# A change to a kernel

A Trainium2 kernel in raw Bass. Each change is traced through the code before it is run; then its result is given, and at the end why.

## The inputs

From the reference program:

~~~python
D_MODEL = 1024
BATCH = 1
SEQ = 256
DEPTH = 1
HEAD_DIM = 64
SB_HEADS = 4
DSA_HEADS = 4
NSA_HEADS = 4
BRANCH_WIDTH = 4 * HEAD_DIM
IDX_HEADS = 4
IDX_DIM = 64
DSA_TOPK = 256
CMP_LEN = 32
CMP_STRIDE = 16
CMP_HIDDEN = 128
SEL_LEN = 64
SEL_TOPN = 16
WINDOW = 512
N_MEM = 256
MEM_HEADS = 4
MEM_HEAD_DIM = 64
D_FF = ((8 * D_MODEL + 3 * 256 - 1) // (3 * 256)) * 256
Q_BLOCK = 128
ROPE_THETA = 10000.0
RMS_EPS = 1e-6
FORCED_SCORE = 1e4
IN_SPLITS = (
    ('q_a', SB_HEADS * HEAD_DIM), ('k_a', SB_HEADS * HEAD_DIM), ('v_a', SB_HEADS * HEAD_DIM),
    ('q_b', DSA_HEADS * HEAD_DIM), ('k_b', HEAD_DIM), ('v_b', HEAD_DIM),
    ('q_idx', IDX_HEADS * IDX_DIM), ('k_idx', IDX_DIM), ('w_idx', IDX_HEADS),
    ('q_c', NSA_HEADS * HEAD_DIM), ('k_cmp', HEAD_DIM), ('v_cmp', HEAD_DIM),
    ('k_sel', HEAD_DIM), ('v_sel', HEAD_DIM), ('k_win', HEAD_DIM), ('v_win', HEAD_DIM),
    ('g_c', NSA_HEADS * 3),
    ('g_merge', 3 * D_MODEL),
)
FOX_HEADS = 8
def setup_inputs(seed=0):
    out = dict(first_inputs(seed))
    for name, value in second_inputs(seed + 1).items():
        if name != "x":
            out[name + "_2"] = value
    return out
def setup_inputs(seed=0):
    import zlib
    import numpy as np
    out = dict(_drawn_inputs(seed))
    spreads = {}
    factors = {'cmp_pos_k': 8.0,
     'cmp_pos_v': 3.814,
     'norm_mem_q': 8.0,
     'norm_mem_kv': 6.516,
     'q_norm_gain_2': 8.0,
     'k_norm_gain_2': 8.0,
     'fox_out_gain_2': 8.0,
     'ret_out_gain_2': 8.0}
    for name, (base, spread) in spreads.items():
        noise = np.random.default_rng([zlib.crc32(name.encode()), seed]).standard_normal(out[name].shape)
        drawn = base * np.exp(spread * noise) if base else spread * noise
        out[name] = __import__('jax').numpy.asarray(drawn.astype(out[name].dtype))
    for name, factor in factors.items():
        out[name] = (out[name] * factor).astype(out[name].dtype)
    return out
~~~

## The kernel

This version passes the check below. Parts that the changes do not touch are left out, as marked.

~~~python
from contextlib import ExitStack
import numpy as np
import concourse.bass as bass
from concourse import mybir
F32 = mybir.dt.float32
F32R = mybir.dt.float32r
ALU = mybir.AluOpType
ACT = mybir.ActivationFunctionType
X = mybir.AxisListType.X
P = 128
T = 256
NT = T // P
# ... lines 13 to 73 left out
def plan():
# ... lines 75 to 82 left out
    for i in range(2, 16):
        blocks += [("mlp_in", i), ("mlp_out", i - 2)]
    blocks += [("mlp_out", 14), ("mlp_out", 15)]
# ... lines 86 to 105 left out
    def block(*b, evac_now=True, ahead=True, hidden_first=False, between=None):
# ... lines 107 to 120 left out
        if evac_now and b[0] not in ("up", "out", "mem_o", "ffn_out", "out2", "mlp_out"):
# ... lines 122 to 290 left out
    for i in range(1, 11):
# ... lines 292 to 302 left out
        if i == 8:
            add("ada_bias", 0, 12)
            add("mod", 0)
# ... lines 306 to 313 left out
    after = {0: [], 1: [("rope2", 0)], 2: [("diag", 4)], 3: [("rstd_row", 4), ("rope2", 1)],
             4: [("turn_ret", 0), ("turn_ret", 1)],
             5: [("turn_ret", 2), ("turn_ret", 3), ("forget",), ("final_norm",)],
             6: [("log_f",), ("fox_square", 0)], 7: [("forget_sum",), ("fox_norm", 0)],
             8: [("fox_square", 1), ("ret_scores", 0), ("ret_scores", 1)],
             9: [("fox_norm", 1)],
# ... lines 320 to 333 left out
    steps([("turn_p", 20), ("turn_p", 21), ("scores", 22), ("scores", 23), ("mix_scale", 0, 1), ("mix_tanh", 0),
           ("mix_gate", 0, 0), ("ada_bias", 12, 20), ("mod", 1)])
# ... lines 336 to 355 left out
    rounds(where["mlp_out", 0])
    add("rstd_row", 6)
    split(where["mlp_out", 0])
# ... lines 359 to 361 left out
    for i in range(2, 16):
# ... lines 363 to 370 left out
        rounds(where["mlp_out", i - 1])
        if i > 2:
            evac(where["mlp_in", i])
        block("mlp_out", i - 2)
# ... lines 375 to 381 left out
    block("mlp_out", 14)
    block("mlp_out", 15)
# ... lines 384 to 422 left out
def weight_stream(w):
# ... lines 424 to 434 left out
    of = dict(
# ... lines 436 to 443 left out
        mlp_out=lambda j: whole_rows(w["w_mlp_out_2"][0], j), ada=ada,
# ... lines 445 to 451 left out
def two_blocks_kernel(nc, d, stream, consts_dram, out_dram):
    parts, blocks, where, raw_order = plan()
    table = [step for part in parts.values() for step in part]
    with ExitStack() as ctx:
        names = {}
        def sb(stack, name, shape, dt=F32):
            return stack.enter_context(nc.sbuf_tensor("sb_" + name, shape, dt))
        def sem(name):
            if name not in names:
                names[name] = ctx.enter_context(nc.semaphore(name))
            return names[name]
# ... lines 463 to 470 left out
        mod = sb(ctx, "mod", [P, 48])
# ... lines 472 to 528 left out
        banks = [ctx.enter_context(nc.psum_tensor(f"bank{b}", [P, 512], F32)) for b in range(8)]
# ... lines 530 to 559 left out
        def shaped(flat, what, s=None):
            kind = what[0]
            if kind in ("up", "out", "ffn_out", "out2", "mlp_out", "mem_o"):
# ... lines 563 to 579 left out
        lease, uses, fills = {}, [0] * 8, [0] * 8
        turn_of = {"stream": 0, "score": 0, "turn": 0}
        POOL = {"stream": (0, 1), "score": (4, 5), "turn": (6, 7)}
        def wait_filled(eng, key):
            b, n, _ = lease[key]
            eng.wait_ge(filled[b], n)
            return banks[b]
        def free(ins, key):
            return ins.then_inc(freed[lease[key][0]], 1)
        def wait_evacuated(eng, key):
            b, _, n = lease[key]
            eng.wait_ge(freed[b], n)
# ... lines 592 to 621 left out
        def _(pe):
            def claim(key, bank):
# ... lines 624 to 629 left out
                lease[key] = (bank, fills[bank] + 1, uses[bank])
                stay_warm(banks[bank], IDLE.get(key, 0))
                return banks[bank]
            def stay_warm(ps, n):
                for _ in range(n):
                    nc.tensor.matmul(ps[:, 0:P], ones[:, :], ones[:, :], start=True, stop=True)
            def fill(ins, key):
                b = lease[key][0]
                fills[b] += 1
                ins.then_inc(filled[b], 1)
            pe.wait_ge(sem("ones_set"), 1)
            def product(out, terms):
                n = len(terms)
                for i, (a_hi, a_lo, b_hi, b_lo) in enumerate(terms):
                    nc.tensor.matmul(out, a_hi, b_hi, start=(i == 0), stop=False)
                    nc.tensor.matmul(out, a_hi, b_lo, start=False, stop=False)
                    last = nc.tensor.matmul(out, a_lo, b_hi, start=False, stop=(i == n - 1))
                return last
            def step(outs, k, pairs, opens=(0,)):
                for i, (out, (a_hi, a_lo), (b_hi, b_lo)) in enumerate(zip(outs, *pairs)):
                    nc.tensor.matmul(out, a_hi, b_hi, start=(k == 0 and i in opens), stop=False,
                                     skip_group_check=True)
                    nc.tensor.matmul(out, a_hi, b_lo, start=False, stop=False, skip_group_check=True)
                    last = nc.tensor.matmul(out, a_lo, b_hi, start=False, stop=(k == KD - 1), skip_group_check=True)
                return last
            def weights(s):
                if s >= 2:
                    pe.wait_ge(sem("lo_ready"), s)
                w = blocks[s]
                return shaped(place(hi, s), w, s), shaped(place(lo, s), w, s)
            def half(n, cut):
                return range(n) if cut is None else range(n // 2 * cut, n // 2 * (cut + 1))
            def by_token(s, key, bank, x_hi, x_lo, n, ready=None, cut=None):
                ps = banks[lease[key][0]] if cut else claim(key, bank)
                w_hi, w_lo = weights(s)
                if ready is not None:
                    for k in half(KD, cut):
                        ready(k)
                        last = step([ps[:, t * n:t * n + n] for t in range(NT)], k, (
                            [(x_hi[:, k, t * P:t * P + P], x_lo[:, k, t * P:t * P + P]) for t in range(NT)],
                            [(w_hi[:, k, :], w_lo[:, k, :])] * NT))
                    return last
                for t in half(NT, cut):
                    tok = slice(t * P, t * P + P)
                    last = product(ps[:, t * n:t * n + n], [
                        (x_hi[:, k, tok], x_lo[:, k, tok], w_hi[:, k, :], w_lo[:, k, :]) for k in range(KD)])
                return last
            def by_feature(s, key, bank, x_hi, x_lo, ready=None, cut=None, wide=0):
                ps = banks[lease[key][0]] if cut else claim(key, bank)
                w_hi, w_lo = weights(s)
                if ready is not None:
                    for k in half(KD, cut):
                        ready(k)
                        last = step([ps[:, m * T:m * T + T] for m in range(2)], k, (
                            [(w_hi[:, k, m * P:m * P + P], w_lo[:, k, m * P:m * P + P]) for m in range(2)],
                            [(x_hi[:, k, :], x_lo[:, k, :])] * 2))
                    return last
                if wide:
                    f = slice(0, P)
                    rows = [x[:, :, :].rearrange("p k t -> p (k t)") for x in (x_hi, x_lo)]
                    for k in range(KD):
                        n = T + 2 if k < wide else T
                        step([ps[:, 0:n]], k, ([(w_hi[:, k, f], w_lo[:, k, f])], [[x[:, k * T:k * T + n] for x in rows]]))
                for m in range(1, 2) if wide else half(2, cut):
                    f = slice(m * P, m * P + P)
                    last = product(ps[:, m * T:m * T + T], [
                        (w_hi[:, k, f], w_lo[:, k, f], x_hi[:, k, :], x_lo[:, k, :]) for k in range(KD)])
                return last
            def accumulate(s, cut, group, x_hi, x_lo, k0, first, last_one):
                w_hi, w_lo = weights(s)
                def bank_of(c):
                    return OUT2_BANK[c] if group == "out2" else c
                for c in half(4, cut):
                    key = (group, c)
                    ps = claim(key, bank_of(c)) if first and key not in lease else banks[bank_of(c)]
                    for m in range(2):
                        f = slice((2 * c + m) * P, (2 * c + m + 1) * P)
                        out = ps[:, m * T:m * T + T]
                        for k in range(2):
                            x1, x2 = x_hi[:, k0 + k, :], x_lo[:, k0 + k, :]
                            nc.tensor.matmul(out, w_hi[:, k, f], x1, start=(first and k == m == 0), stop=False,
                                             skip_group_check=True)
# ... lines 712 to 717 stand in the diff
            def take(s, cut=None):
                kind, j = blocks[s][0], blocks[s][-1]
                key = ("block", s)
                if kind == "proj2" and PROJ2_BLOCKS[j][0] == FF:
                    ps = claim(key, "stream")
                    w_hi, w_lo = weights(s)
                    last = product(ps[0:FH, 0:T], [
                        (w_hi[:, k, :], w_lo[:, k, :], u_hi[:, k, :], u_lo[:, k, :]) for k in range(KD)])
                elif kind == "proj" and j == 8:
                    ps = claim(key, "stream")
                    w_hi, w_lo = weights(s)
                    last = product(ps[0:TAIL, 0:T], [
                        (w_hi[:, k, :], w_lo[:, k, :], u_hi[:, k, :], u_lo[:, k, :]) for k in range(KD)])
                elif kind in ("proj", "proj2"):
                    n = 0 if kind == "proj" else 5
                    bank = j if kind == "proj" and j < 4 else j + 1 if kind == "proj2" and j < 3 else "stream"
                    ready = half_of_first if s == 1 else split_of(n) if j == (kind == "proj2") else None
                    if kind == "proj" and j < 2:
                        last = by_feature(s, key, bank, u_hi, u_lo, ready)
                    else:
                        last = by_token(s, key, bank, u_hi, u_lo, width(s), ready, cut)
                elif kind == "gate":
                    last = by_feature(s, key, "stream", u_hi, u_lo, None, cut)
                elif kind == "mem_k":
                    last = by_feature(s, key, "score", mem_t_hi, mem_t_lo, split_of(1))
                elif kind == "mem_q":
                    last = by_feature(s, key, 1, u_hi, u_lo, split_of(2), cut)
                elif kind == "ffn_in":
                    last = by_feature(s, key, j if j < 2 else "score", u_hi, u_lo, split_of(3) if j == 0 else None, cut, 7 if j in (2, 4, 7) else 0)
                elif kind == "mlp_in":
                    return mlp_in(s, j, cut)
                elif kind == "up":
                    return up(s, j, cut)
                else:
                    if kind == "out":
                        if j == 0:
                            claim((kind, 0), 0)
                        pe.wait_ge(sem("merged_split"), j + 1)
                        args = (merged_hi, merged_lo, 2 * j, j == 0, j == 3)
                    elif kind == "out2":
                        wait_evacuated(pe, ("turn_mixed", j))
                        part = mixed[:, int(j < 2)]
                        args = (part[:, 0], part[:, 1], 2 * (j % 2), j == 2, j == 1)
                    elif kind == "mem_o":
                        claim((kind, 0), 0)
                        for t in range(NT):
                            wait_evacuated(pe, ("turn_mem", t))
                        args = (mem_t_hi, mem_t_lo, 0, True, True)
                    else:
                        n = 11 if kind == "ffn_out" else 16
                        pe.wait_ge(sem("hidden_ready"), 2 * j + 2 if kind == "ffn_out" else 22 + j + 1)
                        args = (hid_hi, hid_lo, 2 * (j % 2), j == 0, j == n - 1)
                    last, key = accumulate(s, cut, kind, *args)
                    if not args[4] and cut != 0:
                        used_at[s] = ("block_used", sum(x[0] == "block_used" for x in used_at.values()) + 1)
                        last.then_inc(sem("block_used"), 1)
                        return
                if cut == 0:
                    return
                fill(last, key)
                used_at[s] = (key,)
                used_at[PROJ2_0] = (("shift", 5),)
            def mlp_in(s, j, cut):
                if j >= RAW_MLP:
                    if j == RAW_MLP:
                        pe.wait_ge(sem("u6_lo"), KD)
                    key = ("block", s)
                    last = by_feature(s, key, MLP_BANK[3 * (j % 2)][0], u_hi, u_lo, None, cut,
                                      7 if j in (6, 9) else 0)
                    if cut != 0:
                        fill(last, key)
                        used_at[s] = (key,)
                    return
                w_hi, w_lo = weights(s)
                keys = [("mlp", j, m) for m in range(2)]
                if j == 0:
                    outs = [claim(keys[m], MLP_BANK[0][m]) for m in range(2)]
                    pe.wait_ge(sem("shift_lo"), KD + 1)
                    for k in range(KD):
                        pe.wait_ge(sem("raw6_lo"), k + 1)
# ... lines 798 to 812 left out
            def mem_v(i):
# ... lines 814 to 817 left out
                ps = banks[0]
# ... lines 819 to 874 left out
            def ssq_cols(n, c=None):
                ps = banks[lease["ssq_cols", n][0]] if c else claim(("ssq_cols", n), "turn")
# ... lines 877 to 939 left out
            def pv_stick(hd):
# ... lines 941 to 945 left out
                o0 = banks[O_BANK[0]][:, HD * hd:HD * hd + HD]
                o1 = banks[O_BANK[0]][:, HD * (4 + hd):HD * (4 + hd) + HD]
# ... lines 948 to 973 left out
            def cmp_product(i, part):
                key = ("cmp_hidden", i)
                w = shaped(raw_ready(pe, ("cmp_w1", i)), ("cmp_w1", i))
                ps = banks[lease[key][0]] if part else claim(key, "turn")
# ... lines 978 to 1054 left out
            def pv(u):
# ... lines 1056 to 1058 left out
                if ("o", g) not in lease:
# ... lines 1060 to 1065 left out
                for m in range(2):
                    at = HD * {"b": 4 * t + 2 * i + m, "c": 2 * i + m, "mem": 4 * t + 2 * i + m, "fox": 2 * i + m}[kind]
                    for kt in range(keys):
# ... lines 1069 to 1074 left out
                        last = nc.tensor.matmul(banks[O_BANK[g]][:, at:at + HD], p, v,
# ... lines 1076 to 1135 left out
            def ret_pv(hd):
# ... lines 1137 to 1142 left out
                o0, o1 = (banks[O_BANK[8 + t]][:, RD * hd:RD * hd + RD] for t in range(NT))
# ... lines 1144 to 1163 left out
        def _(act):
# ... lines 1165 to 1253 left out
            def shift(i):
                act.wait_ge(sem("mod_ready"), i + 1)
                if i:
                    nc.scalar.copy(wide_hi[:, :, T:T + 2], mod[:, 24:32].unsqueeze(2).broadcast_to([P, KD, 2])) \
                        .then_inc(sem("shift_hi"), 1)
                for k in range(0 if i else KD):
                    nc.scalar.activation(shift_hi[:, k, :], ones[:, :], ACT.Copy, scale=mod[:, k:k + 1]) \
# ... lines 1261 to 1264 left out
            def u_norm(n, k):
                act.wait_ge(sem(f"u{n}_scaled"), k + 1)
                at = 24 * (n - 5) + k
                nc.scalar.activation(u_hi[:, k, :], scaled[:, k % 4, :], ACT.Identity, bias=mod[:, at:at + 1]) \
# ... lines 1269 to 1422 left out
        def _(dve):
# ... lines 1424 to 1428 left out
            tt, ts, stt = nc.vector.tensor_tensor, nc.vector.tensor_scalar, nc.vector.scalar_tensor_tensor
# ... lines 1430 to 1489 left out
            def hidden(s):
# ... lines 1491 to 1499 left out
                elif kind == "mlp_in":
# ... lines 1501 to 1509 left out
                    if j >= 2:
                        wait_used(dve, where["mlp_out", j - 2])
# ... lines 1512 to 1523 left out
            def u_split(n, c):
# ... lines 1525 to 1527 left out
                for k in (2 * c, 2 * c + 1):
                    dve.wait_ge(sem(part + "_hi"), k + 1)
                    up, dst = u_of(n)
                    stt(dst[:, k, :], source_of(n)[:, k, :], gain_col(n, k), f32(up[:, k, :]), ALU.mult,
                        ALU.subtract).then_inc(sem(part + "_lo"), 1)
            def shift(i):
                if i:
                    dve.wait_ge(sem("shift_hi"), KD + 1)
                    tt(wide_lo[:, :, T:T + 2], mod[:, 24:32].unsqueeze(2).broadcast_to([P, KD, 2]),
                       f32(wide_hi[:, :, T:T + 2]), ALU.subtract).then_inc(sem("shift_lo"), 1)
                for k in range(0 if i else KD):
                    dve.wait_ge(sem("shift_hi"), k + 1)
                    stt(shift_lo[:, k, :], ones[:, :], mod[:, k:k + 1], f32(shift_hi[:, k, :]), ALU.mult,
                        ALU.subtract).then_inc(sem("shift_lo"), 1)
            def evac_raw(n):
# ... lines 1543 to 1546 left out
                for t in range(NT):
                    last = stt(proj2[:, t, c:c + 256], ps[:, t * T:t * T + T], rstd[:, 5, t:t + 1],
# ... lines 1549 to 1558 left out
            def rstd_of(n):
                key = ("ssq_cols", n)
                ps = wait_filled(dve, key)
                if n == 5:
                    s = ps[:, 0:2 * NT].rearrange("p (t w) -> p w t", w=2)
                    link(ts(mean_square[:, 4, :], s[:, 0, :], 1.0 / D, EPS, ALU.mult, ALU.add))
                    ins = stt(mean_square[:, 5, :], mean_square[:, 4, :], EPS, s[:, 1, :], ALU.mult, ALU.add)
# ... lines 1566 to 1574 left out
            def u_norm(n, k):
# ... lines 1576 to 1584 left out
                stt(u_lo[:, k, :], scaled[:, k % 4, :], mod[:, at:at + 1], f32(u_hi[:, k, :]), ALU.add,
                    ALU.subtract).then_inc(sem(f"u{n}_lo"), 1)
            def u_scale(n, k):
# ... lines 1588 to 1594 left out
                stt(scaled[:, k % 4, :], h[:, k, :], root, rstd_bc[:, ROW_SLOT[n], :], ALU.mult, ALU.mult) \
                    .then_inc(sem(f"u{n}_scaled"), 1)
            turned = [0]
            def wait_turn_hi(key):
                turned[0] += 1
                dve.wait_ge(sem("turn_hi"), turned[0])
                return banks[lease[key][0]]
# ... lines 1602 to 1616 left out
            def weigh_cols():
                gain = cols[:, COL_AT["norm_final"]:COL_AT["norm_final"] + KD]
                nc.vector.memset(weigh[:, :, 0], 1.0)
                link(stt(weigh[:, :, 1], gain, 1.0 / D, gain, ALU.mult, ALU.mult))
# ... lines 1621 to 1644 left out
            def stick(hd):
# ... lines 1646 to 1652 left out
                free(stt(z, ps[:, 0:3 * P], SCALE, cst("strict"), ALU.mult, ALU.add), ("stick", hd))
                wait_evacuated(dve, ("stick", hd))
                nc.vector.engine_nop().then_inc(sem("stick_masked"), 1)
                for i in range(2 if b else 0):
                    dve.wait_ge(sem("log_ready"), hd + i)
                    stt(prob_t[:, i, 0:3 * P], masked[:, i, 0:3 * P], 0.0, prob[:, i, 0:3 * P], ALU.max, ALU.add) \
                        .then_inc(sem("softplus_ready"), 1)
            def suffix(hd):
# ... lines 1661 to 1663 left out
                stt(z, ps[:, 0:3 * P], -1.0, z, ALU.mult, ALU.add).then_inc(sem("stick_summed"), 1)
# ... lines 1665 to 1715 left out
            def cmp_hid():
# ... lines 1717 to 1720 left out
                link(stt(hid_t[:, :, 0:NC], hid_t[:, :, 0:NC], 1.0, hid_x[:, :, 0:NC], ALU.add, ALU.mult))
# ... lines 1722 to 1724 left out
            def cmp_scores():
# ... lines 1726 to 1728 left out
                for t in range(NT):
                    mask = cst("cmpneg")[:, t * NC:t * NC + NC].unsqueeze(1).broadcast_to([P, 4, NC])
                    last = stt(cmp_s[:, t, :, :], src[:, t, :, 0:NC], SCALE, mask, ALU.mult, ALU.add)
# ... lines 1732 to 1754 left out
            def scores(u):
# ... lines 1756 to 1772 left out
                free(stt(dst, src, 1.0 if kind == "fox" else SCALE, mask.unsqueeze(1).broadcast_to([P, 2, n]),
# ... lines 1774 to 1792 left out
                    dve.wait_ge(sem("exp_done"), EXP_ORDER[u] + 1)
                    free(nc.vector.engine_nop(), ("scores", u))
            def o_mem_(t):
                dve.wait_ge(sem("pv_done"), 18 + 2 * t)
                r = rden[:, 12:16, :].rearrange("p u s -> p (u s)")
                if t == 0:
                    for u in (14, 15):
                        free(nc.vector.engine_nop(), ("scores", u))
                    inverse_den(12, 4)
                key = ("o", GROUP["mem"](t))
                free(o_tile(o_mem[:, t, :], banks[lease[key][0]], r, t), key)
            def o_group(g):
                key = ("o", g)
                if g == 1:
                    ps = wait_filled(dve, key)
                    for t in range(NT):
                        last = tt(o_rows[:, t, 512:768].rearrange("p (h c) -> p h c", h=4),
                                  ps[:, t * 256:t * 256 + 256].rearrange("p (h c) -> p h c", h=4),
                                  over(cmp_d[:, 4 * t:4 * t + 4], HD), ALU.mult)
                    free(last, key)
                    return
                done = {0: 4, 3: 8, 4: 12, 2: 16, 8: 24, 6: 28, 7: 32}[g]
                dve.wait_ge(sem("pv_done"), done)
                if g in (0, 2, 8):
                    ps = banks[O_BANK[g]]
                if g == 0:
                    free(ts(o_rows[:, :, 0:256], ps[:, :].rearrange("p (t c) -> p t c", t=NT), 0.5, None, ALU.mult),
                         key)
                elif g in (3, 4):
                    t = g - 3
                    r = inverse_den(4 + 4 * t, 4)
                    link(tt(rden[:, 4 + 4 * t:8 + 4 * t, :], rden[:, 4 + 4 * t:8 + 4 * t, :],
                            gate_c[:, t, :, 1:3], ALU.mult))
                    x = spare.rearrange("p (m c) -> p m c", c=HD)
                    free(tt(x, banks[O_BANK[g]][:, :].rearrange("p (m c) -> p m c", c=HD), over(r, HD), ALU.mult),
                         key)
                    wait_evacuated(dve, key)
                    x = spare.rearrange("p (h s c) -> p h s c", h=4, s=2)
                    dst = o_rows[:, t, 512:768].rearrange("p (h c) -> p h c", h=4)
                    link(tt(dst, dst, x[:, :, 0, :], ALU.add))
                    tt(dst, dst, x[:, :, 1, :], ALU.add).then_inc(sem("branch_c_done"), 1)
                    dve.wait_ge(sem("branch_c_done"), t + 1)
                elif g == 2:
                    r = inverse_den(0, 4)
                    link(ts(r, r, 0.5, None, ALU.mult))
                    for t in range(NT):
                        last = o_tile(o_rows[:, t, 256:512], ps, r, t)
                    free(last, key)
                elif g in (6, 7):
                    t = g - 6
                    if t == 0:
                        for c in range(8):
                            wait_evacuated(dve, ("turn_fox", c))
                    r = inverse_den(16 + 4 * t, 4)
                    free(tt(fox_out[:, t, 0:512].rearrange("p (m c) -> p m c", c=HD),
                            banks[O_BANK[g]][:, :].rearrange("p (m c) -> p m c", c=HD), over(r, HD), ALU.mult), key)
                else:
                    for t in range(NT):
                        free(nc.vector.tensor_copy(ret_rows[t], banks[O_BANK[8 + t]][:, :]), ("o", 8 + t))
            def merge(i, c):
                j = UP_ORDER[i]
                key = ("up", j, c)
                ps = wait_filled(dve, key)
                g = gates[:, 8 * j + 2 * c:8 * j + 2 * c + 2, :].rearrange("p m n -> p (m n)")
                dst = merged[:, c, :]
                x = (dst, part_of(c), part_of(c + 4))[i]
                if i == 2 and c >= 2:
                    dve.wait_ge(sem("branch_merged"), c - 1)
                dve.wait_ge(sem("gate_ready"), 4 * j + c + 1)
                free(stt(x, g, 1.0, ps[:, :], ALU.add, ALU.mult), key)
            def merge_sum(c):
                wait_evacuated(dve, ("up", UP_ORDER[2], c))
                dve.wait_ge(sem("branch_merged"), c + 1)
                dst = merged[:, c, :]
                tt(dst, dst, part_of(c + 4), ALU.add).then_inc(sem("all_merged"), 1)
            def merged_lo_(c):
                dve.wait_ge(sem("merged_hi_ready"), c + 1)
                two = slice(2 * c, 2 * c + 2)
                tt(merged_lo[:, two, :].rearrange("p m n -> p (m n)"), merged[:, c, :],
                   f32(merged_hi[:, two, :].rearrange("p m n -> p (m n)")), ALU.subtract) \
# ... lines 1873 to 1878 stand in the diff
                        dve.wait_ge(sem(f"x{n}_loaded"), 16)
                x, two = ps[:, :].rearrange("p (m n) -> p m n", m=2), slice(2 * c, 2 * c + 2)
                if i < 3:
                    free(tt(h[:, two, :], h[:, two, :], x, ALU.add), key)
                    return
                for m in range(2):
                    k = 2 * c + m
                    gate = mod[:, 24 * (i - 3) + 16 + k:24 * (i - 3) + 17 + k]
                    last = stt(h[:, k, :], x[:, m, :], gate, h[:, k, :], ALU.mult, ALU.add)
                free(last, key)
            def final_norm():
                wait_evacuated(dve, ("rstd_row", 4))
                for k in range(KD):
                    at = COL_AT["norm_final"] + k
                    last = stt(h[:, k, :], h[:, k, :], cols[:, at:at + 1], rstd_bc[:, ROW_SLOT[4], :],
                               ALU.mult, ALU.mult)
                link(last)
            def ada(j):
                x = shaped(raw_ready(dve, ("ada", j)), ("ada", j))
                if j == 0:
                    dve.wait_ge(sem("c_ready"), 1)
                for m in range(2):
                    ins = stt(x[:, m, :], x[:, m, :], 1.0, c_row[:, :], ALU.mult, ALU.mult,
                              accum_out=mod[:, 2 * j + m:2 * j + m + 1])
                ins.then_inc(sem("ada_ready"), 1)
            def ada_bias(j0, j1):
                dve.wait_ge(sem("ada_ready"), j1)
                c = COL_AT["b_ada"]
                some = slice(2 * j0, 2 * j1)
                link(tt(mod[:, some], mod[:, some], cols[:, c + 2 * j0:c + 2 * j1], ALU.add))
            def modulation(i):
                new = mod[:, 24 * i + 8:24 * i + 16]
                if i == 0:
                    gain = cols[:, COL_AT["norm_final"]:COL_AT["norm_final"] + KD]
                    ins = stt(scale1[:, i, :], new, 1.0, gain, ALU.add, ALU.mult)
                else:
                    ins = ts(scale1[:, i, :], new, 1.0, None, ALU.add)
                ins.then_inc(sem("mod_ready"), 1)
                dve.wait_ge(sem("mod_ready"), i + 1)
            def squares(x, scratch, dst, n, last=True):
                link(tt(scratch, x, x, ALU.mult))
                link(nc.vector.tensor_reduce(dst, scratch.rearrange("p (h c) -> p h c", c=n), X, ALU.add))
                ins = ts(dst, dst, n * EPS, None, ALU.add)
                if last:
                    ins.then_inc(sem("head_squares"), 1)
            def fox_square(s):
                c = (FQ, FK)[s]
                wait_evacuated(dve, ("block", where["proj2", PROJ2_LAST[c]]))
                for t in range(NT):
                    squares(proj2[:, t, c:c + 512], masked[:, t, :], fstat[:, s, FH * t:FH * t + FH], HD, t == 1)
                dve.wait_ge(sem("head_squares"), s + 1)
            def fox_norm(s):
                dve.wait_ge(sem("head_rstd"), s + 1)
                dve.wait_ge(sem("gains_loaded"), 16 * 5)
                root = HD ** 0.5
                if s == 0:
                    ts(gain_q, gain_q, SCALE * root, None, ALU.mult)
                    link(ts(gain_k, gain_k, root, None, ALU.mult))
                gain = (gain_q, gain_k)[s].unsqueeze(1).broadcast_to([P, FH, HD])
                for t in range(NT):
                    x = proj2[:, t, (FQ, FK)[s]:(FQ, FK)[s] + 512].rearrange("p (h c) -> p h c", c=HD)
                    dst = aug[:, t, s, :, 0:HD]
                    link(tt(dst, x, over(fstat[:, s, FH * t:FH * t + FH], HD), ALU.mult))
                    last = tt(dst, dst, gain, ALU.mult)
                last.then_inc(sem("aug_ready"), 1)
            def forget():
                key = ("forget",)
                ps = wait_filled(dve, key)
                dve.wait_ge(sem("gains_loaded"), 16 * 5)
                free(tt(logit[:, :, :], ps[:, 0:NT * FH].rearrange("p (t h) -> p t h", t=NT),
                        b_forget.unsqueeze(1).broadcast_to([P, NT, FH]), ALU.add), key)
                wait_evacuated(dve, key)
            def log_f():
                dve.wait_ge(sem("soft_ready"), 1)
                stt(soft[:, :, :], logit[:, :, :], 0.0, soft[:, :, :], ALU.min, ALU.subtract) \
                    .then_inc(sem("log_f_ready"), 1)
                nc.vector.memset(aug[:, :, 0, :, HD], 1.0)
                nc.vector.memset(aug[:, :, 1, :, HD + 1], 1.0)
            def forget_sum():
                key = ("forget_sum",)
                ps = wait_filled(dve, key)
                x = ps[:, 0:NT * FH].rearrange("p (t h) -> p t h", t=NT)
                nc.vector.tensor_copy(aug[:, :, 0, :, HD + 1], x)
                free(ts(aug[:, :, 1, :, HD], x, -1.0, None, ALU.mult), key)
                wait_evacuated(dve, key)
                nc.vector.engine_nop().then_inc(sem("aug_ready"), 1)
            def rope2(s):
                wait_evacuated(dve, ("block", where["proj2", PROJ2_LAST[(RQ, RK)[s]]]))
                for t in range(NT):
                    x = proj2[:, t, (RQ, RK)[s]:(RQ, RK)[s] + 512].rearrange("p (h a c) -> p h a c", h=RH, a=2)
                    a, b = (masked[:, i, :].rearrange("p (h a c) -> p h a c", h=RH, a=2) for i in range(2))
                    cs, sn, ns = (cst(w)[:, 64 * t:64 * t + 64] for w in ("cos2", "sin2", "nsin2"))
# ... lines 1971 to 1989 left out
                else:
                    wait_evacuated(dve, ("o", 6 + t))
                    squares(fox_rows[t], proj2[:, t, FK:FK + 512], fstat[:, 3 + t, 0:FH], HD)
            def mix_scale(part, t):
                i = 3 + t if part else 2
                n = HD if part else RD
                dve.wait_ge(sem("head_rstd"), i + 1)
                x = fox_rows[t] if part else ret_rows[t]
                r = fstat[:, i, 0:FH] if part else fstat[:, i, RH * t:RH * t + RH]
                heads_x = x.rearrange("p (h c) -> p h c", c=n)
                link(tt(heads_x, heads_x, over(r, n), ALU.mult))
                gain = out_gain[:, 0:512] if part else out_gain[:, 512:1024]
                link(stt(x, x, 0.5 * float(np.sqrt(n)), gain, ALU.mult, ALU.mult))
            def mix_gate(part, t):
                dve.wait_ge(sem("mix_tanh"), 1 + part)
                x = fox_rows[t] if part else ret_rows[t]
                if part:
                    last = stt(x, proj2[:, t, FOG:FOG + 512], 1.0, x, ALU.add, ALU.mult)
                else:
                    th = proj2[:, t, RQ:RQ + 512]
                    link(stt(th, th, 1.0, proj2[:, t, RG:RG + 512], ALU.add, ALU.mult))
                    last = tt(x, x, th, ALU.mult)
                last.then_inc(sem("mix_done"), 1)
            run({"first_round": first_residue, "round_half": half_residue, "residue": residue, "evac": evac, "scale": scale, "hidden": hidden, "u_split": u_split,
                 "ssq_sum": ssq_sum, "rstd": rstd_of, "diag": diag_of, "u_norm": u_norm, "shift": shift,
                 "evac_raw": evac_raw, "turn_o": turn_o, "turn_mem": turn_mem,
                 "turn_mixed": turn_mixed, "weigh_cols": weigh_cols, "rope1": rope1, "stick": stick, "suffix": suffix,
                 "index": index, "topk": topk, "turn_cmp": turn_cmp, "cmp_hidden": cmp_hidden, "cmp_hid": cmp_hid,
                 "cmp_scores": cmp_scores, "gates_c": gates_c_, "turn_cmp_p": turn_cmp_p, "scores": scores, "turn_p": turn_p,
                 "o_group": o_group, "merge": merge, "merge_sum": merge_sum, "merged_lo": merged_lo_, "residual": residual,
                 "o_mem": o_mem_, "scores_read": scores_read,
                 "final_norm": final_norm, "ada": ada, "ada_bias": ada_bias, "mod": modulation,
                 "fox_square": fox_square, "fox_norm": fox_norm, "forget": forget, "log_f": log_f, "forget_sum": forget_sum,
                 "rope2": rope2, "ret_scores": ret_scores, "mix": mix, "mix_scale": mix_scale, "mix_gate": mix_gate})
        @block.sync
        def _(sp):
            def load(dst, src, signal):
                sp.dma_start(dst, src).then_inc(sem(signal) if isinstance(signal, str) else signal, 16)
            half = NCOLS + KD * T // 2
            for i, n in enumerate((slice(0, half), slice(half, NCOLS + KD * T))):
                load(hx[:, n], d["x"][:, n], f"x{i}_loaded")
                for c in (2 * i, 2 * i + 1):
                    quarter = slice(512 * c, 512 * c + 512)
                    load(raw[:, 0, quarter], stream[0, :, quarter], f"first{c}_loaded")
            for i in range(2):
                n = slice(BLOCK // 2 * i, BLOCK // 2 * (i + 1))
                load(raw[:, 1, n], stream[1, :, n], f"half{i}_loaded")
            for i, what in enumerate(raw_order):
                if i >= RAW:
                    before = raw_order[i - RAW]
                    if before == ("split", 0):
                        sp.wait_ge(sem("first_lo"), 4)
                    elif before[0] == "split":
                        sp.wait_ge(sem("lo_ready"), before[1])
                    elif before[0] == "ada":
                        sp.wait_ge(sem("ada_ready"), before[1] + 1)
                    else:
                        wait_filled(sp, ("cmp_hidden", before[1]))
                b = blocks[what[1]] if what[0] == "split" else what
                n = KD * width(what[1]) if what[0] == "split" else BLOCK
                if i >= 2:
                    load(raw[:, i % RAW, 0:n], stream[i, :, 0:n], raw_loaded[i % RAW])
                if i == 2:
                    load(const[:, 0:P], consts_dram[:, 0:P], "ident_loaded")
                if i == 5:
                    load(c_row[:, :], d["c_2"].rearrange("a c -> (a c)").partition_broadcast(P), "c_loaded")
                if i == 4:
                    load(const[:, P:DECAY_AT], consts_dram[:, P:DECAY_AT], "const_loaded")
                if b == ("out", 2):
                    sp.wait_ge(sem("branch_merged"), 4)
                    load(mem_t[:, :, :], d["mem"], "mem_loaded")
                if i == 5:
                    for m in range(2):
                        load(w2k[:, m, :], d["cmp_w2_k"][0], "w2_loaded")
                    load(w2v[:, :], d["cmp_w2_v"][0], "w2_loaded")
                if b == ("ffn_in", 7):
                    sp.wait_ge(sem("hidden_ready"), 1)
                    for dst, src in ((gain_q, d["q_norm_gain_2"][0]), (gain_k, d["k_norm_gain_2"][0]),
                                     (b_forget, d["b_forget_2"][0]),
                                     (out_gain[:, 0:512], d["fox_out_gain_2"][0].rearrange("h c -> (h c)")),
# ... lines 2070 to 2080 stand in the diff
    nc = bacc.Bacc("TRN2", target_bir_lowering=False, num_devices=1,
                   dynamic_dma_scratch_size=8192)
    arrays, d = {}, {}
    for name in SMALL:
        a = np.ascontiguousarray(inputs[name])
        arrays[f"in_{name}"] = a
        d[name] = nc.dram_tensor(f"in_{name}", a.shape, mybir.dt.from_np(a.dtype), kind="ExternalInput").ap()
    x = np.concatenate([columns_of(inputs), feature_major(inputs["x"]).reshape(P, -1)], 1)
    for name, a in (("x", x), ("mem", feature_major(inputs["mem"]))):
        arrays[f"in_{name}"] = a
        d[name] = nc.dram_tensor(f"in_{name}", a.shape, F32, kind="ExternalInput").ap()
    arrays["in_stream"] = weight_stream(inputs)
    stream = nc.dram_tensor("in_stream", arrays["in_stream"].shape, F32, kind="ExternalInput").ap()
    arrays["in_constants"] = constants()
    consts_dram = nc.dram_tensor("in_constants", (P, CONSTS), F32, kind="ExternalInput").ap()
    out = nc.dram_tensor("out", (P, KD, T), F32, kind="ExternalOutput").ap()
    two_blocks_kernel(nc, d, stream, consts_dram, out)
    r = run_bass_kernel_spmd(nc, [arrays], core_ids=[0])
    return np.ascontiguousarray(r.results[0]["out"].transpose(2, 1, 0)).reshape(1, T, D)
~~~

## The check

Each version is built for the chip and then run in the instruction-level simulator with its race detector on. The run must end, and the outputs must be finite and agree with the reference within bounds. A version can fail by a data race, a semaphore race, a deadlock, NaN or inf, wrong values, a read of memory that it has not written, or a refusal by the build. The simulator fills memory that was never written with NaN and refuses most reads of bytes that still belong to an earlier tile.

## Change 1, to the kernel above

~~~diff
--- before.py
+++ after.py
@@ -712,6 +712,8 @@
                             nc.tensor.matmul(out, w_hi[:, k, f], x2, start=False, stop=False, skip_group_check=True)
                             last = nc.tensor.matmul(out, w_lo[:, k, f], x1, start=False, stop=last_one and k == 1,
                                                     skip_group_check=True)
+                        if group == "mlp_out" and last_one and c == 3 and m == 0:
+                            last.then_inc(sem("tail_filled"), 1)
                     if last_one and c < 3:
                         fill(last, key)
                 return last, (group, 3)
@@ -1873,6 +1875,19 @@
                     .then_inc(sem("merged_split"), 1)
             def residual(i, c):
                 key = (("out", "mem_o", "ffn_out", "out2", "mlp_out")[i], c)
+                if i == 4 and c == 3:
+                    dve.wait_ge(sem("tail_filled"), 1)
+                    ps = banks[lease[key][0]]
+                    for m in range(2):
+                        k = 2 * c + m
+                        if m:
+                            wait_filled(dve, key)
+                        last = stt(h[:, k, :], ps[:, m * T:m * T + T], mod[:, 24 * (i - 3) + 16 + k:24 * (i - 3) + 17 + k],
+                                   h[:, k, :], ALU.mult, ALU.add)
+                        if m == 0:
+                            last.then_inc(sem("tail_done"), 1)
+                    free(last, key)
+                    return
                 ps = wait_filled(dve, key)
                 if i == 0 and c == 0:
                     for n in range(2):
@@ -2070,11 +2085,15 @@
                                      (out_gain[:, 512:1024], d["ret_out_gain_2"][0].rearrange("h c -> (h c)"))):
                         load(dst, src.partition_broadcast(P), "gains_loaded")
                     load(decays[:, :], consts_dram[:, DECAY_AT:CONSTS], "decays_loaded")
-            for c in range(4):
+            for c in range(3):
                 two = slice(2 * c, 2 * c + 2)
                 wait_evacuated(sp, ("mlp_out", c))
                 load(out_dram[:, two, :], h[:, two, :], "stored")
-            sp.wait_ge(sem("stored"), 16 * 4)
+            sp.wait_ge(sem("tail_done"), 1)
+            load(out_dram[:, 6, :], h[:, 6, :], "stored")
+            wait_evacuated(sp, ("mlp_out", 3))
+            load(out_dram[:, 7, :], h[:, 7, :], "stored")
+            sp.wait_ge(sem("stored"), 16 * 5)
 def kernel(**inputs):
     import concourse.bacc as bacc
     from concourse.bass_utils import run_bass_kernel_spmd
~~~

### Trace

1. The hunks in order.
 - `accumulate`: for `mlp_out`, final block, `c == 3`, `m == 0`, the last matmul increments a new semaphore `tail_filled`.
 - `residual(4, 3)`: a new branch. It waits for `tail_filled`, runs an stt for k=6 from `ps[:, 0:256]`, signals the new `tail_done`, then waits for `filled` and runs an stt for k=7 from `ps[:, 256:512]`, then frees the bank.
 - `sync`: the store loop runs over three pairs. Rows 6 and 7 of `h` are then stored separately, and the final wait goes from 64 to 80.

2. Is `tail_filled` incremented exactly once, and on an instruction with no other increment? `last_one` is `j == n - 1`, with n = 16 for `mlp_out`, so only block 15 qualifies. With `cut` None, c runs 0..3. With `cut` 0 it is 0,1 and with `cut` 1 it is 2,3. In either form c=3, m=0 occurs once. At that point `last` is the `w_lo` matmul of k=1, m=0. `fill(last, key)` in `take` acts on `last` as reassigned by m=1. The semaphore therefore reaches 1 once, with a single waiter. No double increment occurs.

3. Does `tail_filled` = 1 mean that the m=0 half is complete? The increment is on the matmul itself. The Trainium skill's TensorE page states that matmuls start and end in program order. All earlier blocks' terms for m=0, from j=0 to 14, precede it on the same queue. Columns 0:256 of the bank hold their final sum at that moment, so the value read would be the right one.

4. Which bank is involved, and what does TensorE do next? For group `mlp_out`, `bank_of(c)` returns `c`, because only `out2` uses `OUT2_BANK`. For c=3 the tensor is `banks[3]`, declared `[P, 512]` F32, which is 2048 bytes per partition and exactly one bank. m=0 writes bytes 0 to 1023 and m=1 writes bytes 1024 to 2047 of the same bank, over all 128 partitions, hence all four quadrants.
 After the m=0 increment the loop goes on to m=1: two values of k with three matmuls each, so six more matmuls of 256 columns into bank 3. Nothing in that path waits on the Vector engine. `weights(s)` was called before the loop, and `claim` is skipped because `first` is False for j=15.

5. What holds the Vector read back until those six matmuls are done? The branch begins `dve.wait_ge(sem("tail_filled"), 1)` and takes `ps = banks[lease[key][0]]` directly. For m=0 the guard `if m: wait_filled(dve, key)` is not taken. The stt on `ps[:, 0:256]` therefore follows only the m=0 matmul. `wait_filled` stands after it, before the k=7 stt. Before the change `ps = wait_filled(dve, key)` preceded both reads, so all twelve of the last block's matmuls in bank 3 were done first.
 The bytes read, 0 to 1023, are disjoint from the bytes written, 1024 to 2047. The Trainium skill's PSUM page nevertheless puts the rule at bank × 32-partition quadrant: a TensorE write and a VectorE access to one bank and quadrant at the same time collide, even at disjoint columns, and colliding reads mostly return wrong data.

6. Could the schedule keep them apart anyway? Ahead of this branch the Vector engine would handle c=2, which waits for the c=2 fill. Assuming that order, TensorE needs six matmuls for c=3, m=0 and six for m=1 after that fill. At 256 columns, and if each streams one column per cycle at 2.4 GHz, each takes about 109 ns, so m=0 ends about 0.65 µs and m=1 about 1.3 µs after the fill. The c=2 residual is two PSUM-source operations of about (120+256)/0.96 = 390 ns each, about 0.8 µs together. The k=6 read then starts near 0.8 µs, inside the m=1 interval from 0.65 to 1.3 µs. The order in which the left-out plan adds the residuals is not printed, but no order of them adds a wait on the m=1 matmuls. The suspicion holds.

7. Are the values and operands of the new branch right? For k=6 and 7 the gate column is 24·1+16+k = 46 and 47, inside `mod`'s 48 columns and equal to the old expression. `ps[:, m*T:m*T+T]` equals the old `x[:, m, :]`. Each stt has one PSUM tensor input and one SBUF tensor input plus a `[P,1]` scalar, the form used before. Nothing changes arithmetically.

8. Are the stores ordered? `h[:, 6, :]` is written by the stt that increments `tail_done`, and the sync queue waits for 1 before storing row 6. The k=7 stt then writes only row 7. Row 7 is stored after `wait_evacuated(sp, ("mlp_out", 3))`, whose increment is on the k=7 stt. The rows are disjoint 1 KiB runs, so the row 6 transfer and the row 7 write do not meet.

9. Does the count on `stored` add up? Three pair stores and two single-row stores make five increments of 16, which is 80. The one wait asks for the whole total, so partial counts from transfers in flight cannot satisfy it early. No other waiter is added.

10. Can the new waits deadlock? TensorE does not wait on `tail_done` or on the k=6 read. The Vector engine waits for TensorE, and sync waits for the Vector engine. The chain runs one way, so it ends.

11. Weighing: semaphore counts, output rows, operands and waits close. The access that stays open is the k=6 read of bank 3, issued after `tail_filled` while six TensorE writes to bank 3 in the same quadrants remain unordered with it. By the rough timing above they overlap. The race detector should meet this as a PSUM bank conflict before any comparison of values. The remaining doubt is whether the check works on bytes alone, in which case the disjoint columns would pass with correct values. The forecast is a data race of the PSUM bank kind.

Verdict before the run: it fails with a data race (chance of passing: 17 in 100).

### Result

The version failed with a data race.

~~~text
PsumBankConflict: PSUM bank conflict (core 0): DVE READ(bank3) and the earlier PE WRITE(bank3) both use PSUM bank 3, partitions 0-31, and nothing orders them: the earlier instruction is PE instruction #6100 and engine DVE is only synchronized with PE instructions through #6094.
Prior Instruction I-6788 :  PE Matmult out=[dt.float32@bank3_set+256:[[512, 128], [1, 256]]] in=[dt.float32r@sb_hid_hi_set+768:[[1024, 128], [1, 256]], dt.float32r@sb_lo_set+1920:[[6528, 128], [1, 128]]] start_tensor_calc=False stop_tensor_calc=True tile_size=(128, 128) tile_position=(0, 0)  update:S[bank3_filled]++1
Current Instruction I-9636 : DVE TensorScalarPtr wait:S[tail_filled]>=1 out=[dt.float32@sb_h_set+1656:[[2168, 128], [1, 256]]] in=[dt.float32@bank3_set:[[512, 128], [1, 256]], dt.float32@sb_mod_set+46:[[48, 128], [1, 1]], dt.float32@sb_h_set+1656:[[2168, 128], [1, 256]]] op0=AluOpType.mult reverse0=False op1=AluOpType.add reverse1=False apply_transpose=False is_tensor_scalar_addr=False is_scalar_tensor_tensor=True is_tensor_tensor_scan=False negate_second_output=False  update:S[tail_done]++1
~~~

## Trying a fix

Steps 4 and 5 found it: PE #6100, the `w_lo` matmul that raises `bank3_filled`, writes bank 3 from column 256, while the DVE read raising `tail_done` is ordered only through #6094, the `tail_filled` matmul. The repair tried here orders both reads after `filled`.

~~~diff
--- before.py
+++ after.py
@@ -713,6 +713,4 @@
                             last = nc.tensor.matmul(out, w_lo[:, k, f], x1, start=False, stop=last_one and k == 1,
                                                     skip_group_check=True)
-                        if group == "mlp_out" and last_one and c == 3 and m == 0:
-                            last.then_inc(sem("tail_filled"), 1)
                     if last_one and c < 3:
                         fill(last, key)
@@ -1877,10 +1875,7 @@
                 key = (("out", "mem_o", "ffn_out", "out2", "mlp_out")[i], c)
                 if i == 4 and c == 3:
-                    dve.wait_ge(sem("tail_filled"), 1)
-                    ps = banks[lease[key][0]]
+                    ps = wait_filled(dve, key)
                     for m in range(2):
                         k = 2 * c + m
-                        if m:
-                            wait_filled(dve, key)
                         last = stt(h[:, k, :], ps[:, m * T:m * T + T], mod[:, 24 * (i - 3) + 16 + k:24 * (i - 3) + 17 + k],
                                    h[:, k, :], ALU.mult, ALU.add)
~~~

`wait_filled` before the loop puts the k=6 and k=7 reads behind the last matmul in bank 3, as before the change. `tail_filled` then has no waiter and goes. Row 6 still leaves on `tail_done`, ahead of row 7. What remains untested is the separate stores: row 6 is read by the transfer while row 7 is written, on disjoint bytes, and five stores make 80. A second fault there looks unlikely. Chance of passing: 94 in 100.

The patched version passed the check.

The run confirms that both reads of bank 3 now stand in an order that the check accepts, and that the separate row stores and the total of 80 pass with it; the patched version was not run on a chip. The patch cures the fault. It gives up the overlap of the k=6 read with the m=1 matmuls, and keeps row 6's store from having to wait for the k=7 result.

## Why change 1 failed

The deciding rule, from the Trainium skill's PSUM page, goes by bank and 32-partition quadrant, so disjoint columns give no protection. Before the change `ps = wait_filled(dve, key)` stood ahead of both reads and supplied the order. On a chip (not run), overlapping accesses would raise `PSUM_COLLISION`, and colliding reads mostly return wrong data.

The trace in hindsight. The forecast was right, for the right cause; steps 4 and 5 decided it and hold. Step 6 rests on a guess: the order of the residuals is left out and its times are estimates. The verdict does not need them, since the checker reports missing order. The result settles step 11's doubt whether disjoint columns would pass: they do not. The row stores, the total of 80 and the absence of a deadlock, from steps 8 to 10, stand in the patched version too.

To carry over. When a signal is moved to the middle of a matmul group so that another engine can read a finished part, check whether later matmuls still write the same PSUM bank and quadrant: disjoint columns do not separate the two engines.
